# Interleaving of the output-gate projection with the Fourier branch, and the work split for the last modulation half

A Trainium2 kernel in Tile, reviewed for correctness before it was run.

## The reference

~~~python
import jax, jax.numpy as jnp
from jax import lax
import numpy as np
D_MODEL = 2048
BATCH = 1
SEQ = 128
DEPTH = 1
DEC_BATCH = 1
DEC_SEQ = 256
PAST_LEN = 128
GRID_W = 64
GLA_HEADS = 4
GLA_DK = 128
GLA_DV = 256
GLA_KEY_WIDTH = GLA_HEADS * GLA_DK
GLA_VAL_WIDTH = GLA_HEADS * GLA_DV
GLA_RANK = 16
GLA_TAU = 16.0
FOURIER_GROUPS = 4
FOURIER_GROUP_DIM = 256
FOURIER_WIDTH = FOURIER_GROUPS * FOURIER_GROUP_DIM
IN_COLS = 2 * GLA_KEY_WIDTH + 2 * GLA_VAL_WIDTH + 2 * GLA_RANK + FOURIER_WIDTH
FFN_HIDDEN = ((8 * D_MODEL + 3 * 256 - 1) // (3 * 256)) * 256
N_MOD = 6
EPS = 1e-6
kernel_name = "hybrid_gla_fnet_diffusion_step"
def rmsnorm(x, g):
    xf = x.astype(jnp.float32)
    y = xf * lax.rsqrt(jnp.mean(xf * xf, axis=-1, keepdims=True) + EPS)
    return (y * g.astype(jnp.float32)).astype(x.dtype)
def gla_chunked(q, k, v, log_a, s0, n_chunks):
    bsz, nh, t, dk = q.shape
    dv = v.shape[-1]
    c = t // n_chunks
    qc = q.reshape(bsz, nh, n_chunks, c, dk)
    kc = k.reshape(bsz, nh, n_chunks, c, dk)
    vc = v.reshape(bsz, nh, n_chunks, c, dv)
    lc = log_a.reshape(bsz, nh, n_chunks, c, dk)
    b = jnp.cumsum(lc, axis=3)
    total = b[:, :, :, -1:, :]
    q_in = qc * jnp.exp(b)
    k_in = kc * jnp.exp(-b)
    k_out = kc * jnp.exp(total - b)
    mask = jnp.tril(jnp.ones((c, c), dtype=bool))
    att = jnp.where(mask, jnp.einsum('bhnid,bhnjd->bhnij', q_in, k_in), 0.0)
    o_intra = jnp.einsum('bhnij,bhnjv->bhniv', att, vc)
    decay = jnp.exp(total[:, :, :, 0, :])
    def step(state, xs):
        qi, ko, vi, dec = xs
        o = jnp.einsum('bhid,bhdv->bhiv', qi, state)
        state = state * dec[..., None] + jnp.einsum('bhid,bhiv->bhdv', ko, vi)
        return state, o
    xs = (jnp.moveaxis(q_in, 2, 0), jnp.moveaxis(k_out, 2, 0),
          jnp.moveaxis(vc, 2, 0), jnp.moveaxis(decay, 2, 0))
    s_fin, o_inter = lax.scan(step, s0, xs)
    o = o_intra + jnp.moveaxis(o_inter, 0, 2)
    return o.reshape(bsz, nh, t, dv), s_fin
def mixer(h, s0_f, s0_b, n_chunks, lw):
    bsz, t, _ = h.shape
    proj = h @ lw['w_in']
    splits = np.cumsum([GLA_KEY_WIDTH, GLA_KEY_WIDTH, GLA_VAL_WIDTH, GLA_VAL_WIDTH,
                        GLA_RANK, GLA_RANK]).tolist()
    q, k, v, g, lr_f, lr_b, fo = jnp.split(proj, splits, axis=-1)
    def heads(z, d):
        return z.astype(jnp.float32).reshape(bsz, t, GLA_HEADS, d).transpose(0, 2, 1, 3)
    qh = heads(q, GLA_DK) * (GLA_DK ** -0.5)
    kh = heads(k, GLA_DK)
    vh = heads(v, GLA_DV)
    la_f = heads(jax.nn.log_sigmoid((lr_f @ lw['w_a2_fwd'] + lw['b_a_fwd']).astype(jnp.float32)) / GLA_TAU, GLA_DK)
    la_b = heads(jax.nn.log_sigmoid((lr_b @ lw['w_a2_bwd'] + lw['b_a_bwd']).astype(jnp.float32)) / GLA_TAU, GLA_DK)
    o_f, s_f = gla_chunked(qh, kh, vh, la_f, s0_f.astype(jnp.float32), n_chunks)
    flip = lambda z: jnp.flip(z, axis=2)
    o_b, s_b = gla_chunked(flip(qh), flip(kh), flip(vh), flip(la_b), s0_b.astype(jnp.float32), n_chunks)
    o = o_f + flip(o_b)
    o = o * lax.rsqrt(jnp.mean(o * o, axis=-1, keepdims=True) + EPS)
    o = o * lw['gla_out_norm'].astype(jnp.float32)[None, :, None, :]
    o = o.transpose(0, 2, 1, 3).reshape(bsz, t, GLA_VAL_WIDTH)
    o = (o * jax.nn.silu(g.astype(jnp.float32))).astype(h.dtype)
    fg = fo.astype(jnp.float32).reshape(bsz, t, FOURIER_GROUPS, FOURIER_GROUP_DIM)
    f = jnp.fft.fft2(fg, axes=(1, 3), norm='ortho').real
    f = f.reshape(bsz, t, FOURIER_WIDTH).astype(h.dtype)
    gates = jax.nn.sigmoid(h @ lw['w_gate'] + lw['b_gate'])
    g_a, g_b = jnp.split(gates, 2, axis=-1)
    merged = g_a * (o @ lw['w_br_gla']) + g_b * (f @ lw['w_br_four'])
    return merged @ lw['w_out'], s_f, s_b
def layer(x, cond, s0_f, s0_b, n_chunks, lw):
    mod = jax.nn.silu(cond) @ lw['w_ada'] + lw['b_ada']
    sh1, sc1, ga1, sh2, sc2, ga2 = [m[:, None, :] for m in jnp.split(mod, N_MOD, axis=-1)]
    h = rmsnorm(x, lw['norm_pre_mix']) * (1.0 + sc1) + sh1
    m, s_f, s_b = mixer(h, s0_f, s0_b, n_chunks, lw)
    x = x + ga1 * rmsnorm(m, lw['norm_post_mix'])
    h = rmsnorm(x, lw['norm_pre_ffn']) * (1.0 + sc2) + sh2
    ff = (jax.nn.silu(h @ lw['w_ffn_gate']) * (h @ lw['w_ffn_up'])) @ lw['w_ffn_down']
    x = x + ga2 * rmsnorm(ff, lw['norm_post_ffn'])
    return x, s_f, s_b
def setup_inputs(seed: int = 0) -> dict:
    key = jax.random.key(seed)
    ks = jax.random.split(key, 32)
    f32 = jnp.float32
    nrm = lambda i, shape, s: (jax.random.normal(ks[i], shape, f32) * s)
    gain = lambda i, shape: 1.0 + 0.05 * jax.random.normal(ks[i], shape, f32)
    st_shape = (DEC_BATCH, DEPTH, GLA_HEADS, GLA_DK, GLA_DV)
    return {
        'x_prompt': nrm(0, (BATCH, SEQ, D_MODEL), 1.0),
        'x_sample': nrm(1, (DEC_BATCH, DEC_SEQ, D_MODEL), 1.0),
        'state_gla_fwd': nrm(2, st_shape, 1.0),
        'state_gla_bwd': nrm(3, st_shape, 1.0),
        'c': nrm(4, (DEC_BATCH, D_MODEL), 1.0),
        'c_ctx': nrm(5, (D_MODEL,), 1.0),
        'w_ada': nrm(6, (DEPTH, D_MODEL, N_MOD * D_MODEL), D_MODEL ** -0.5),
        'b_ada': nrm(7, (DEPTH, N_MOD * D_MODEL), 0.02),
        'norm_pre_mix': gain(8, (DEPTH, D_MODEL)),
        'norm_post_mix': gain(9, (DEPTH, D_MODEL)),
        'norm_pre_ffn': gain(10, (DEPTH, D_MODEL)),
        'norm_post_ffn': gain(11, (DEPTH, D_MODEL)),
        'w_in': nrm(12, (DEPTH, D_MODEL, IN_COLS), D_MODEL ** -0.5),
        'w_a2_fwd': nrm(13, (DEPTH, GLA_RANK, GLA_KEY_WIDTH), GLA_RANK ** -0.5),
        'b_a_fwd': nrm(14, (DEPTH, GLA_KEY_WIDTH), 0.1),
        'w_a2_bwd': nrm(15, (DEPTH, GLA_RANK, GLA_KEY_WIDTH), GLA_RANK ** -0.5),
        'b_a_bwd': nrm(16, (DEPTH, GLA_KEY_WIDTH), 0.1),
        'gla_out_norm': gain(17, (DEPTH, GLA_HEADS, GLA_DV)),
        'w_br_gla': nrm(18, (DEPTH, GLA_VAL_WIDTH, D_MODEL), GLA_VAL_WIDTH ** -0.5),
        'w_br_four': nrm(19, (DEPTH, FOURIER_WIDTH, D_MODEL), FOURIER_WIDTH ** -0.5),
        'w_gate': nrm(20, (DEPTH, D_MODEL, 2 * D_MODEL), D_MODEL ** -0.5),
        'b_gate': nrm(21, (DEPTH, 2 * D_MODEL), 0.02),
        'w_out': nrm(22, (DEPTH, D_MODEL, D_MODEL), D_MODEL ** -0.5),
        'w_ffn_gate': nrm(23, (DEPTH, D_MODEL, FFN_HIDDEN), D_MODEL ** -0.5),
        'w_ffn_up': nrm(24, (DEPTH, D_MODEL, FFN_HIDDEN), D_MODEL ** -0.5),
        'w_ffn_down': nrm(25, (DEPTH, FFN_HIDDEN, D_MODEL), FFN_HIDDEN ** -0.5),
    }
def reference(x_prompt, x_sample, state_gla_fwd, state_gla_bwd, c, c_ctx, w_ada, b_ada,
              norm_pre_mix, norm_post_mix, norm_pre_ffn, norm_post_ffn, w_in,
              w_a2_fwd, b_a_fwd, w_a2_bwd, b_a_bwd, gla_out_norm, w_br_gla, w_br_four,
              w_gate, b_gate, w_out, w_ffn_gate, w_ffn_up, w_ffn_down):
    ctx_chunks = x_prompt.shape[1] // GRID_W
    rows = x_sample.shape[1] // GRID_W
    bp = x_prompt.shape[0]
    zero_state = jnp.zeros((bp, GLA_HEADS, GLA_DK, GLA_DV), jnp.float32)
    cond_ctx = c_ctx[None, :]
    xp, xs = x_prompt, x_sample
    new_f, new_b = [], []
    for l in range(DEPTH):
        lw = dict(w_ada=w_ada[l], b_ada=b_ada[l], norm_pre_mix=norm_pre_mix[l],
                  norm_post_mix=norm_post_mix[l], norm_pre_ffn=norm_pre_ffn[l],
                  norm_post_ffn=norm_post_ffn[l], w_in=w_in[l], w_a2_fwd=w_a2_fwd[l],
                  b_a_fwd=b_a_fwd[l], w_a2_bwd=w_a2_bwd[l], b_a_bwd=b_a_bwd[l],
                  gla_out_norm=gla_out_norm[l], w_br_gla=w_br_gla[l], w_br_four=w_br_four[l],
                  w_gate=w_gate[l], b_gate=b_gate[l], w_out=w_out[l],
                  w_ffn_gate=w_ffn_gate[l], w_ffn_up=w_ffn_up[l], w_ffn_down=w_ffn_down[l])
        xp, s_f, s_b = layer(xp, cond_ctx, zero_state, zero_state, ctx_chunks, lw)
        new_f.append(s_f)
        new_b.append(s_b)
        xs, _, _ = layer(xs, c, state_gla_fwd[:, l], state_gla_bwd[:, l], rows, lw)
    new_state_gla_fwd = jnp.stack(new_f, axis=1)
    new_state_gla_bwd = jnp.stack(new_b, axis=1)
    return (xp, xs, new_state_gla_fwd, new_state_gla_bwd)
_drawn_inputs = setup_inputs
def setup_inputs(seed=0):
    import zlib
    import numpy as np
    out = dict(_drawn_inputs(seed))
    spreads = {}
    factors = {'state_gla_fwd': 6.813, 'state_gla_bwd': 6.951, 'gla_out_norm': 3.031, 'b_gate': 8.0}
    for name, (base, spread) in spreads.items():
        noise = np.random.default_rng([zlib.crc32(name.encode()), seed]).standard_normal(out[name].shape)
        drawn = base * np.exp(spread * noise) if base else spread * noise
        out[name] = __import__('jax').numpy.asarray(drawn.astype(out[name].dtype))
    for name, factor in factors.items():
        out[name] = (out[name] * factor).astype(out[name].dtype)
    return out
~~~

## The kernel before

This version passed the check below.

Parts that the change does not touch are left out, as marked.

~~~python
import math
from contextlib import ExitStack
import numpy as np
import concourse.bass as bass
import concourse.tile as tile
from concourse import mybir
from concourse._compat import with_exitstack
from concourse.masks import make_identity
F32 = mybir.dt.float32
F32R = mybir.dt.float32r
U32 = mybir.dt.uint32
U16 = mybir.dt.uint16
AF = mybir.ActivationFunctionType
ALU = mybir.AluOpType
PSUM = bass.MemoryType.PSUM
DRAM = bass.MemoryType.DRAM
ENG = mybir.EngineType
P = 128
D = 2048
KT = D // P
TC = 128
TL = 256
T = TC + TL
CH = 64
NH = 4
DK = 128
DV = 256
TAU = 16.0
EPS = 1e-6
FF = 5632
FT = FF // P
FC = 4
NFC = FT // FC
G = 1024
XU = 2
GD = 256
C_TRI = 0
C_MASK = 512
C_SELS = 640
C_SELR = C_SELS + 2
C_COEF = C_SELR + 64
C_SEL3 = C_COEF + 2
HC, HL = TC // 2 + 1, TL // 2 + 1
HT = HC + HL
HO = TC // 2 - 1 + TL // 2 - 1
C_CR = C_SEL3 + 96
D_CE, D_CS = 0, 129
D_CB = D_CS + 128
D_TA = D_CB + 4 * 129
D_TB = D_TA + HT
D_SA = D_TB + HT
D_SB = D_SA + HL
ND = D_SB + HC
NC = C_CR + ND
# ... lines 55 to 96 left out
def tile_step(ctx: ExitStack, tc: tile.TileContext, a, o):
    nc = tc.nc
    PE, ACT, DVE, POOL, SP = nc.tensor, nc.scalar, nc.vector, nc.gpsimd, nc.sync
    ctx.enter_context(nc.allow_non_contiguous_dma(reason="small column loads"))
    const = ctx.enter_context(tc.tile_pool(name="const", bufs=1))
    actp = ctx.enter_context(tc.tile_pool(name="actp", bufs=1))
    wp = ctx.enter_context(tc.tile_pool(name="wp", bufs=4))
    dram = ctx.enter_context(tc.tile_pool(name="dram", bufs=1, space=DRAM))
    cond = const.tile([P, KT, 2], F32, name="cond")
    SP.dma_start(cond, a["cond"])
    eps_t = const.tile([P, 1], F32, name="eps_t")
    ones = const.tile([P, P], F32, name="ones")
    POOL.memset(eps_t, EPS)
    POOL.memset(ones, 1.0)
    ident = const.tile([P, P], F32, name="ident")
    make_identity(nc, ident)
    cols = const.tile([P, 6, KT], F32, name="cols_b")
    norms = const.tile([P, 4, KT], F32, name="norms")
    bgate = const.tile([P, 32], F32, name="bgate")
    gnorm = const.tile([P, 8], F32, name="gnorm")
    mods = const.tile([P, 6, KT, 2], F32, name="mods")
    bsc1 = const.tile([P, 2, KT], F32, name="bsc1")
    msx = const.tile([P, 3], F32, name="msx")
    coef = const.tile([P, 32], F32, name="coef")
    selr = const.tile([P, 64], F32, name="selr")
    tmp1 = const.tile([P, 1], F32, name="tmp1")
    ctx.enter_context(tc.manual_schedule(engines={ENG.PE, ENG.Activation, ENG.DVE, ENG.Pool}))
    segs = ((0, TC, 0), (TC, T, 1))
    def alloc_A():
        return tuple(actp.tile([P, KT, T], F32R, tag=f"A_{n}", name=f"A_{n}") for n in ("hi", "lo"))
    def alloc_r(t, name):
        return tuple(actp.tile([P, 8, T], F32R, tag=f"{t}_{n}", name=f"{name}_{n}") for n in ("hi", "lo"))
    def halves(t):
        tl = [actp.tile([P, 8, T], F32, tag=f"{t}_{n}", name=f"{t}{n}") for n in ("hi", "lo")]
        return lambda k: tl[k // 8][:, k % 8, :], tl
    def two(w, i):
        return [w[i, 0], w[i, 1]]
    srcs = [a["w_v"][k] for k in range(KT)]
    QK = (4, 5, 6, 7, 2, 3)
    GF, FO0 = 22, 24
    for i in QK:
        srcs += two(a["w_in"], i)
    kinds = {}
    for i in range(32):
        srcs += two(a["w_gate"], i)
        if i >= FO0:
            g, kh = divmod(i - FO0, 2)
            for n in range(2):
                kinds[len(srcs)] = f"p{n}"
                srcs.append(a["w_in"][16 + 2 * g + n, kh])
    mix_order, n_b = [], 0
    for i in range(8):
        k = (0, 1, 1, 2, 1, 2, 1, 2)[i]
        mix_order += [("o", i)] + [("b", n_b + j) for j in range(k)]
        n_b += k
    for i in range(KT):
        mix_order.append(("a", i))
        if i % 2 == 0 and n_b < KT:
            mix_order.append(("b", n_b))
            n_b += 1
    for b, i in mix_order:
        if b == "o":
            srcs += two(a["w_in"], 8 + i)
        elif b == "b":
            kinds[len(srcs)] = "fold"
            srcs.append(a["w_br_four"][i])
        else:
            srcs.append(a["w_br_gla"][i])
    for i in range(KT):
        srcs += two(a["w_out"], i)
    HEAD = 3
    ffn_order = [(kind, 0, j) for j in range(FC) for kind in "gu"]
    def down_src(c, n, kh):
        return a["w_d"][c, 2 * n : 2 * n + 2, :, 512 * kh : 512 * kh + 512].rearrange("i p x -> p i x")
    first = [two(a["w_" + kind], j) for kind, _, j in ffn_order[:HEAD]]
    srcs += [f[g] for g in range(2) for f in first]
    for kind, _, j in ffn_order[HEAD:]:
        srcs += two(a["w_" + kind], j)
    srcs = iter(enumerate(srcs))
    raws, ready = [], []
    def load(raw=None):
        n, src = next(srcs, (0, None))
        if src is not None:
            kind = kinds.get(n)
            if kind == "p0":
                raw = fold_in[0].tile([P, G], F32, tag="rp0", name="rp0")
            elif raw is None:
                raw = wp.tile([P, G], F32, tag="raw", name="raw", bufs=2)
# ... lines 185 to 187 left out
    def fold(raw):
        ws = fold_in[0].tile([P, 2, 4, P], F32, tag="ws", name="ws")
        w = raw.rearrange("p (g i c) -> p i g c", g=4, i=2)
        DVE.tensor_add(ws[:, 0], w[:, 0], w[:, 1])
        DVE.tensor_sub(ws[:, 1], w[:, 1], w[:, 0])
        return ws.rearrange("p i g c -> p (i g c)")
    half_done = []
    def split(at=None, eng=DVE, hold=False, defer=None):
        if raws:
# ... lines 197 to 200 left out
            if kind == "p1":
                r0 = first_of.pop()
                ws = fold_in[0].tile([P, G], F32, tag="ws", name="ws")
                DVE.tensor_add(ws, r0, raw)
                DVE.tensor_sub(r0, r0, raw)
                for x in (ws, r0):
                    hi, lo = (wp.tile([P, G], F32R, tag=t, name=t, bufs=4) for t in ("whi", "wlo"))
# ... lines 208 to 211 left out
            hi, lo = (
                p.tile([P, G], F32R, tag=t, name=n, bufs=b)
                for n, (p, t, b) in zip(("whi", "wlo"), at or ((wp, "whi", 4), (wp, "wlo", 4)))
            )
            if pairs:
                raw = fold(raw)
            def rest():
# ... lines 219 to 221 left out
                ready.append((hi, lo))
            if pairs and hold:
                half_done.append(rest)
            else:
                rest()
    def settle():
        if half_done:
            half_done.pop()()
    def push(at=None, eng=DVE, hold=False):
        if not raws:
            load()
        split(at, eng, hold)
    def take():
        return ready.pop(0)
    def grab(hold=False):
        w = take()
        push(hold=hold)
        return w
    def step(side):
        if side is not None:
            next(side, None)
    def gemm(dst, w, x, kts, n=P, n0=0, k0=0, first=True, last=True):
        for k in range(kts):
            for j, (wi, xi) in enumerate(((0, 0), (0, 1), (1, 0))):
# ... lines 246 to 249 left out
    def proj(pool, x, dst, side=None):
        p = pool.tile([P, T], F32, tag="mm", name="pmm")
        for g in range(2):
# ... lines 253 to 255 left out
            step(side)
    def paced(gen, rate):
        due = 0.0
        while True:
# ... lines 260 to 281 left out
    def rows(pool, dst, r, bufs=2):
        dg = pool.tile([P, T], F32, tag="sq", name="diag", bufs=bufs)
# ... lines 284 to 286 left out
    hf_d = dram.tile([P, KT, T], F32, name="hf_d")
    hT = alloc_A()
    psm = ctx.enter_context(tc.tile_pool(name="psm", bufs=3, space=PSUM))
    pss = ctx.enter_context(tc.tile_pool(name="pss", bufs=5, space=PSUM))
    with ExitStack() as s:
        pa = s.enter_context(tc.tile_pool(name="pa", bufs=1))
        spad = pa.tile([P, KT, 32], F32, name="spad")
        POOL.memset(spad, 0.0)
        pb = s.enter_context(tc.tile_pool(name="pb", bufs=2))
        slabs = {}
        def load_slab(kb):
            slabs[kb] = [pb.tile([P, KT // 2, 256], F32, tag="slab", name="slab", bufs=5) for _ in range(2)]
# ... lines 299 to 301 left out
        def load_w(kb):
            load()
            xraw[kb] = pb.tile([P, XU * P], F32, tag="xraw", name="xraw", bufs=2)
            SP.dma_start(xraw[kb], a["w_x"][kb])
        def split_w(kb, defer):
            hi, lo = (wp.tile([P, G], F32R, tag=n, name=n, bufs=4) for n in ("whi", "wlo"))
# ... lines 308 to 324 left out
        cst = pa.tile([P, 2], F32, name="cstA")
# ... lines 326 to 329 left out
        wlr = pa.tile([P, KT, 32], F32, name="wlr")
# ... lines 331 to 348 left out
        scr = actp.tile([P, 8, T], F32, tag="B_lo", name="scr")
        pv = [psm.tile([P, 512], F32, tag="mm", name="pv") for _ in range(3)]
        pv += [pss.tile([P, 512], F32, tag="side", name="pv") for _ in range(3)]
        pgm = pss.tile([P, 512], F32, tag="side", name="pgm")
        pgv, pmod = pgm[:, 0:256], pgm[:, 256:264]
        px = pss.tile([P, T], F32, tag="side", name="px")
# ... lines 355 to 377 left out
        xacc = [pa.tile([P, T], F32, name=f"xacc{u}") for u in range(XU)]
        lracc = pa.tile([P, T], F32, name="lracc")
        def flush(acc, first, dst=None):
            if first:
                DVE.tensor_copy(acc, px)
            else:
                DVE.tensor_add(dst if dst is not None else acc, acc, px)
        def xprod(u, kb, w):
            def mm():
                for j, (x_, w_) in enumerate(passes(w)):
                    PE.matmul(px, w_[:, u * P : (u + 1) * P], hT[x_][:, kb, :], start=j == 0, stop=j == 2)
            return mm, lambda dst=None: flush(xacc[u], kb == 0, dst)
        def lrprod(kb):
            def mm():
                for q in range(4):
                    PE.matmul(
# ... lines 394 to 399 left out
        qs = [pa.tile([P, T], F32, name=f"qsA{n}") for n in range(2)]
# ... lines 401 to 413 left out
        r0 = pa.tile([P, 3], F32, name="r0")
# ... lines 415 to 418 left out
        ev = pb.tile([P, 256], F32, tag="ev", name="ev")
# ... lines 420 to 422 left out
        rstd = pa.tile([P, T], F32, name="rstdA")
        prev = None
        for kb in range(KT):
# ... lines 426 to 430 left out
            if kb == KT - 1:
                load()
                pre = pb.tile([P, KT // 2, 256], F32, tag="slab", name="pre", bufs=5).rearrange("p a b -> p (a b)")
                for n in range(2):
                    load(pre[:, G * n : G * n + G])
            wait = kb in (1, 2)
            if kb and not wait:
                gemv(kb)
            todo = []
# ... lines 440 to 457 left out
            if kb:
                ev = pb.tile([P, 256], F32, tag="ev", name="ev")
# ... lines 460 to 478 left out
            for lo, hi, c in segs:
# ... lines 480 to 483 left out
                if kb == 0:
                    ACT.activation(
                        hT[0][:, kb, lo:hi], xr[:, lo:hi], AF.Identity,
                        bias=mods[:, 0, kb, c : c + 1], scale=mods[:, 1, kb, c : c + 1],
                    )
            flushes[1]()
            if kb:
                split_act(hT[0][:, kb, :], hT[1][:, kb, :], hf)
            else:
                ACT.copy(rstd, px)
                DVE.tensor_sub(hT[1][:, kb, :], hf, hT[0][:, kb, :].bitcast(F32))
            if kb:
                if not wait:
                    vprod(kb - 1, prev[0], (1,))
                pe_x(2)
# ... lines 499 to 509 left out
        qk = actp.tile([P, 8, T], F32, tag="C_hi", name="qk")
# ... lines 511 to 516 left out
        vr = [actp.tile([P, 3, 1024], F32R, tag=t, name="vr") for t in ("B_hi", "B_lo")]
        for t in range(3):
            vprod(KT - 1, prev[0], range(3), (t,))
            if t < XU:
                mm, fl = xprod(t, KT - 1, prev[1])
                mm()
                fl(qk[:, t, :])
            for g in range(2):
# ... lines 525 to 530 left out
    adap = ctx.enter_context(tc.tile_pool(name="adap", bufs=1))
    cpad = []
    def ada_rest(todo):
        for m in todo:
            for half in range(2):
                acc = adap.tile([P, 2, 1024], F32, tag="adacc", name="adacc")
                by_pe = (m, half) == (todo[-1], 1)
                if by_pe:
                    while not cpad:
                        yield
                    pr = pss.tile([P, 256], F32, tag="side", name="pr")
                    def fetch_w(k):
                        w = adap.tile([P, 1024], F32, tag="adaw", name="adaw", bufs=2)
                        SP.dma_start(w, a["w_ada"][m - 2, half, k])
                        return w
                    ws = [fetch_w(0)]
                    for k in range(KT):
                        if k < KT - 1:
                            ws.append(fetch_w(k + 1))
                        w = ws.pop(0)
                        for j in range(4):
                            PE.matmul(
                                pr[32 * j : 32 * j + 32, :], cpad[0][:, k, :], w[:, j * 256 : (j + 1) * 256],
                                start=k == 0, stop=k == KT - 1,
                            )
                        yield
                for k in range(0 if by_pe else KT):
                    w = adap.tile([P, 1024], F32, tag="adaw", name="adaw", bufs=2)
                    SP.dma_start(w, a["w_ada"][m - 2, half, k])
                    for c in range(2):
                        if k == 0:
                            DVE.tensor_scalar_mul(acc[:, c, :], w, cond[:, k, c : c + 1])
                        else:
                            DVE.scalar_tensor_tensor(
                                acc[:, c, :], w, cond[:, k, c : c + 1], acc[:, c, :], op0=ALU.mult, op1=ALU.add,
                            )
                    yield
                if not by_pe:
                    yield
                    pr = pss.tile([P, 256], F32, tag="side", name="pr")
                    for c in range(2):
                        for j in range(4):
                            PE.matmul(
                                pr[32 * j : 32 * j + 32, :], selr[:, 32 * c : 32 * c + 32],
                                acc[:, c, j * 256 : (j + 1) * 256], start=c == 0, stop=c == 1,
                            )
                ev = acc[:, 0, 0:256]
                ACT.copy(ev, pr)
                yield
                pt = pss.tile([P, 2, P], F32, tag="side", name="ptm")
                for b in range(2):
                    PE.transpose(pt[:, b, :], ev[:, b * P : (b + 1) * P], ident)
                src = pt.rearrange("p b (j r) -> p j b r", r=32)
                mh = mods[:, m, 8 * half : 8 * half + 8, :]
                for c in range(2):
                    DVE.tensor_copy(mh[:, :, c].rearrange("p (j b) -> p j b", b=2), src[:, :, :, c])
                bc = lambda v: v[:, 8 * half : 8 * half + 8].unsqueeze(2).to_broadcast([P, 8, 2])
                DVE.tensor_add(mh, mh, bc(bsc1[:, 1, :] if m == 4 else cols[:, m, :]))
                w1 = {2: 1, 4: 2, 5: 3}.get(m)
                if w1 is not None:
                    DVE.tensor_mul(mh, mh, bc(norms[:, w1, :]))
    gates_d = dram.tile([32, P, T], F32, name="gates_d")
    qT, kT = qk[:, 0:4, :], qk[:, 4:8, :]
    def on(t, h):
        return qk[:, h:8:4, t * P : (t + 1) * P]
    rate = [1.0]
    ada_gen = ada_rest((2, 3, 4))
    ada = paced(ada_gen, rate)
    mid = ctx.enter_context(ExitStack())
    pk = mid.enter_context(tc.tile_pool(name="pk", bufs=1))
    wnr = pk.tile([P, 8, KT], F32, name="wnr")
    def gate_unit(i, side):
        def dst(p):
            g = pk.tile([P, T], F32, tag="gz", name="gz", bufs=2)
            ACT.activation(g, p, AF.Identity, bias=bgate[:, i : i + 1])
            SP.dma_start(gates_d[i], g)
        proj(psm, hT, dst, side)
    with ExitStack() as s:
        pg = s.enter_context(tc.tile_pool(name="pg", bufs=1))
        cg = actp.tile([P, 8 * T], F32R, tag="C_lo", name="cg")
        tri, a2, lr = cg[:, 0:512], cg[0:98, 768:1792], cg[0:98, 7 * T : 8 * T]
        part = pg.tile([P, 512], F32R, name="a2part")
        raw3 = [pg.tile([P, 768], F32, tag=t, name="raw3") for t in ("la", "lah", "lal")]
# ... lines 614 to 620 left out
        mask = pg.tile([P, 2, CH], U32, name="mask")
        ss = pg.tile([P, 3, 4], F32, name="ss")
# ... lines 623 to 626 left out
        def column(n):
            src = a["w_in"][16 + n // 2, n % 2].rearrange("p (k c) -> p k c", c=P)[:, :, 0]
            POOL.dma_start(wnr[:, n // 2, 8 * (n % 2) : 8 * (n % 2) + 8], src)
        def gla():
            def split2(tags, src):
                out = [pg.tile([P, src.shape[1], src.shape[2]], F32R, tag=t, name="part") for t in tags]
                split_act(*out, src)
                return out
            def mm3(dst, w, x, first, last):
                for j, (wi, xi) in enumerate(((0, 0), (0, 1), (1, 0))):
                    PE.matmul(dst, w[wi], x[xi], start=first and j == 0, stop=last and j == 2)
            for h in range(NH):
                vh = [[v[:, t, h * DV : (h + 1) * DV] for v in vr] for t in range(3)]
                kr = pss.tile([P, 3, P], F32, tag="side", name="kr")
                for t in range(3):
                    PE.transpose(kr[:, t, :], kT[:, h, t * P : (t + 1) * P], ident)
                krs = pg.tile([P, 3, P], F32, tag="krs", name="krs")
                ACT.copy(krs, kr)
                att = pg.tile([P, 3, P], F32, tag="att", name="att")
# ... lines 646 to 650 left out
                for d in range(2):
                    s0.append(pg.tile([P, 1, DV], F32, tag=f"s0{d}", name="s0"))
# ... lines 653 to 656 left out
                z = [pss.tile([P, n, 2, P], F32, tag="side", name="z") for n in (2, 1)]
# ... lines 658 to 663 left out
                la = pg.tile([P, 3, 2, P], F32, tag="la", name="la")
# ... lines 665 to 671 left out
                lah, lal = (pg.tile([P, 3, 2, P], F32R, tag=t, name=t) for t in ("lah", "lal"))
# ... lines 673 to 677 left out
                for d in range(2):
                    bT = pss.tile([P, T], F32, tag="side", name="bT")
# ... lines 680 to 685 left out
                    sx = pss.tile([P, 2, P], F32, tag="side", name="sx")
# ... lines 687 to 690 left out
                    eb = pg.tile([P, T], F32, tag=f"eb{d}", name="eb")
                    ACT.activation(eb, bT, AF.Exp)
                    ki = pg.tile([P, T], F32, tag=f"ki{d}", name="ki")
                    ACT.activation(ki, bT, AF.Exp, scale=-1.0)
                    ko = pg.tile([P, 2, P], F32, tag=f"ko{d}", name="ko")
                    ACT.activation(ko, sx, AF.Exp)
                    qi = pg.tile([P, T], F32, tag=f"qi{d}", name="qi")
# ... lines 698 to 702 left out
                    kc = pg.tile([P, 3, CH], F32, tag=f"kc{d}", name="kc")
                    DVE.tensor_mul(kc, chunks(ki)[:, :, d, :], tot.to_broadcast([P, 3, CH]))
                    dc = pg.tile([P, 1], F32, tag=f"dc{d}", name="dc")
# ... lines 706 to 715 left out
                for d in range(2):
                    ats.append(pss.tile([P, 3, CH], F32, tag="side", name="at"))
# ... lines 718 to 720 left out
                cr = pss.tile([P, 3, CH], F32, tag="side", name="cr")
# ... lines 722 to 733 left out
                am = pg.tile([P, 3, CH], F32, tag="am", name="am")
# ... lines 735 to 751 left out
                apt = pg.tile([P, 2, 3, P], F32R, tag="la", name="ap")
# ... lines 753 to 755 left out
                qpt = [pg.tile([P, 2, 3, P], F32R, tag=t, name="qp") for t in ("lah", "lal")]
# ... lines 757 to 760 left out
                S = {}
                for d in range(2):
                    for n in range(2):
                        t = n * (1 + d)
                        dl = pss.tile([P, DV], F32, tag="side", name="dl")
                        mm3(dl, [k[:, n, :] for k in kp[d]], vh[t], True, True)
                        new = pg.tile([P, 1, DV], F32, tag=f"S{d}{n}", name="S")
# ... lines 768 to 776 left out
                for t in range(3):
                    po = pss.tile([P, DV], F32, tag="side", name="po")
# ... lines 779 to 784 left out
                    junk = pg.tile([P, DV], F32, tag="krs", name="junk")
                    ACT.activation(junk, po, AF.Square, accum_out=ss[:, t, h : h + 1])
                    yield
            rs = pg.tile([P, 3, 4], F32, name="rs")
# ... lines 789 to 798 left out
        plr = pss.tile([P, T], F32, tag="side", name="plr")
# ... lines 800 to 825 left out
    four_d = dram.tile([KT, P, T], F32, name="four_d")
    with ExitStack() as s:
        pf_ = s.enter_context(tc.tile_pool(name="pdft", bufs=1))
        pw = 448
        cd = pf_.tile([P, ND], F32, name="cd")
        SP.dma_start(cd, a["consts"][:, C_CR:NC])
        d2 = pf_.tile([P, 2 * pw], F32R, name="d2")
        nyq = pf_.tile([P, 2, P], F32, name="nyq")
        POOL.memset(nyq, 0.0)
        bn = pf_.tile([P, HT], F32, name="bn")
        sx = s.enter_context(ExitStack())
        pxe = sx.enter_context(tc.tile_pool(name="pxe", bufs=1))
        fold_in.append(pxe)
        fx = actp.tile([P, 2, 4, T], F32, tag="C_lo", name="fx")
        def fetch(b):
            SP.dma_start(fx[:, b % 2], hf_d[:, 4 * b : 4 * b + 4, :])
        fetch(0)
        fetch(1)
        xe = pxe.tile([P, KT, 2, HT], F32R, name="xe")
        xo = alloc_r("B", "xo")
        wn4 = pxe.tile([P, G], F32, tag="ws", name="wn4")[:, 0 : 32 * KT].rearrange("p (k c) -> p k c", c=32)
# ... lines 847 to 849 left out
        bnp = pss.tile([P, HT], F32, tag="side", name="bnp")
# ... lines 851 to 878 left out
        cl = actp.tile([P, 6 * pw + HT], F32R, tag="C_lo", name="edT")
# ... lines 880 to 884 left out
        def dft():
# ... lines 886 to 891 left out
            for g in range(4):
# ... lines 893 to 895 left out
                xc = [pf_.tile([P, 2, 2, P], F32, tag=f"xc{m}", name="xc") for m in range(2)]
                px = pss.tile([P, 2, 129], F32, tag="side", name="px")
# ... lines 898 to 901 left out
                py = pss.tile([P, 2, P], F32, tag="side", name="py")
# ... lines 903 to 912 left out
                for m, (x, part) in enumerate(((eT, even), (dT, odd))):
                    pp = pss.tile([P, HT], F32, tag="side", name="pp")
# ... lines 915 to 917 left out
            pn = pss.tile([P, HT], F32, tag="side", name="pn")
# ... lines 919 to 930 left out
        for i in range(FO0, 32):
            gate_unit(i, sd)
            g, kh = divmod(i - FO0, 2)
            if kh == 0:
                pfo = [psm.tile([P, 2 * n], F32, tag="mm", name="pfo") for n in (HT, HO)]
                fs[g] = [pf_.tile([P, n], F32, tag=f"fs{j}", name="fs") for j, n in enumerate((HT, HO))]
# ... lines 937 to 951 left out
        pc = s.enter_context(tc.tile_pool(name="pc", bufs=1))
        fold_in.append(pc)
        wn = pc.tile([P, D], F32R, name="wn")
        oT = alloc_r("B", "o")
        def nyq_weights():
            n = D // 2
            for h in range(2):
                wr = pc.tile([P, n], F32, tag="wr", name="wr")
# ... lines 960 to 973 left out
        gates, raw_gates = {}, []
        gorder = iter([u for u in mix_order if u[0] != "o"])
        def gate_of():
            u = next(gorder, None)
            if u is not None:
                b, i = u
                g = pc.tile([P, T], F32, tag="gate", name="gate", bufs=4)
                SP.dma_start(g, gates_d[i + (16 if b == "b" else 0)])
                y = None
                if b == "a":
                    y = pc.tile([P, T], F32, tag="yb", name="yb", bufs=4)
                    SP.dma_start(y, four_d[i])
                gates[u] = g, y
                raw_gates.append(g)
            if raw_gates and (u is None or len(raw_gates) > 1):
                g = raw_gates.pop(0)
                ACT.activation(g, g, AF.Sigmoid)
        def gcol(p, i):
            pt = pss.tile([P, T], F32, tag="side", name="pt")
            for t in range(3):
                PE.transpose(pt[:, t * P : (t + 1) * P], on(t, i // 2)[:, i % 2, :], ident)
            g = pc.tile([P, T], F32, tag="gs", name="gs")
# ... lines 996 to 998 left out
        def four(i):
            w = grab(hold=True)
            d = pc.tile([P, 2, HT], F32, tag="fd", name="fd")
            y = pc.tile([P, T], F32, tag="yb", name="y", bufs=4)
            for m, x in enumerate((eT, dT)):
                pf = (pss if m else psm).tile([P, 512], F32, tag="side" if m else "mm", name="pf")
                for k in range(4):
                    c = slice(512 * m + k * P, 512 * m + (k + 1) * P)
                    PE.matmul(pf[:, 0 : 2 * HT], w[0][:, c], x[k], start=k == 0, stop=False)
                    PE.matmul(pf[:, 0:HT], w[1][:, c], x[k][:, 0:HT], start=False, stop=m == 1 and k == 3)
                if m == 0:
                    PE.matmul(pf[:, 0:HT], wn[0:96, i * P : (i + 1) * P], pnr[0:96], start=False, stop=True)
                ACT.copy(d[:, m], pf[:, HT : 2 * HT])
                DVE.tensor_add(d[:, m], d[:, m], pf[:, 0:HT])
# ... lines 1013 to 1022 left out
        def side():
            while True:
                next(df, None)
                for _ in range(2):
                    next(nw, None)
                next(ada, None)
                yield
        sd = side()
        mT, late = None, []
        for b, i in mix_order:
            if b == "o":
                rate[0] = 0.25
                if i == 1:
                    gate_of()
                proj(psm, hT, lambda p: gcol(p, i), sd)
                if i == 1:
                    gate_of()
                rate[0] = 0.0
                continue
            if b == "b":
                four(i)
            else:
                if mT is None:
                    mT = alloc_A()
                p = psm.tile([P, T], F32, tag="mm", name="pmm")
                gemm(p, grab(hold=True), oT, 8)
                g, y = gates.pop((b, i))
                DVE.tensor_mul(g, g, p)
# ... lines 1051 to 1054 left out
                late.append((mT[0][:, i, :], mT[1][:, i, :], y))
                step(sd)
            gate_of()
        split_act(*late.pop())
    mid.close()
    mg32, _ = halves("B")
    x1, x1t = halves("C")
    with ExitStack() as s:
        pe = s.enter_context(tc.tile_pool(name="pe", bufs=2))
        hid_of = lambda: tuple(
            pe.tile([P, FC, T], F32R, tag=f"hid_{n}", name=f"hid_{n}", bufs=1) for n in ("hi", "lo")
        )
        ep = [pe.tile([P, 512], F32, name=f"ep{n}", bufs=1) for n in range(6)]
        pd_stack = s.enter_context(ExitStack())
        pd = pd_stack.enter_context(tc.tile_pool(name="pd", bufs=2))
# ... lines 1070 to 1074 left out
        cpad.append(pd.tile([P, KT, 32], F32, name="cpad", bufs=1))
        POOL.memset(cpad[0], 0.0)
        ACT.copy(cpad[0][:, :, 0:2], cond)
        qs = [pd.tile([P, T], F32, tag=f"qs{n}", name="qs", bufs=1) for n in range(3)]
        def add_sq(total, src, first):
            sq = total if first else pd.tile([P, T], F32, tag="sq", name="sq")
            ACT.activation(sq, src, AF.Square)
            return None if first else sq
        def wout(p, i):
            sq0 = add_sq(qs[0], p, i == 0)
# ... lines 1085 to 1089 left out
            else:
                DVE.tensor_add(qs[0], qs[0], sq0)
                pr = pd.tile([P, T], F32, tag="pr", name="pr")
                DVE.tensor_mul(pr, mg32(i), x1(i))
                DVE.tensor_add(qs[1], qs[1], pr)
                DVE.tensor_add(qs[2], qs[2], sq2)
        def wout_last(p, i):
            sq0, sq2 = (pd.tile([P, T], F32, tag="sq", name="sq") for _ in range(2))
            pr = pd.tile([P, T], F32, tag="pr", name="pr")
# ... lines 1099 to 1101 left out
            ACT.activation(sq2, mg32(i), AF.Square)
            return sq0, pr, sq2
        rate[0] = 1.3
        spare_h = {-4: ((pe, "hid_hi", 1), (pe, "hid_lo", 1)), -2: ((pe, "S0", 1), (pe, "S1", 1))}
        spare_w = ((adap, "adaw", 2), (adap, "adaw", 2))
        raw2 = None
        for i in range(KT):
            p = psm.tile([P, T], F32, tag="mm", name="pmm")
            for g in range(2):
                n = 2 * i + g - 2 * KT
                if n < -6:
                    w = grab()
                else:
                    w = take()
                    if raw2 is None:
                        raw2 = adap.tile([P, 2, G], F32, tag="adacc", name="raw2")
# ... lines 1118 to 1126 left out
                    if n == -4:
                        load(raw2[:, 1, :])
                gemm(p, w, mT, 8, k0=8 * g, first=g == 0, last=g == 1)
                if g:
                    if i < KT - 1:
                        wout(p, i)
                    else:
                        last3 = wout_last(p, i)
                step(ada)
            if i == KT - 4:
                for _ in ada_gen:
                    pass
        E0, S0, S12 = (pss.tile([P, 2, 3, 64], F32, tag="side", name="pst") for _ in range(3))
        def wide_sum(dst, *src):
            for t in range(3):
                for n, x in enumerate(src):
                    PE.matmul(
                        dst[:, t, :], x[:, t * P : (t + 1) * P], ones[:, 0:64], start=n == 0, stop=n == len(src) - 1,
                    )
        r = pd.tile([P, 2, 3], F32, name="r12", bufs=1)
        u = pd.tile([P, 2, 3], F32, name="u12", bufs=1)
        prow, prow2 = (pss.tile([P, T], F32, tag="side", name="prow") for _ in range(2))
# ... lines 1149 to 1153 left out
        hp = [psm.tile([P, T], F32, tag="mm", name="pmm") for _ in range(HEAD - 1)]
# ... lines 1155 to 1157 left out
        wide_sum(E0[:, 0], qs[0])
        wide_sum(S0[:, 0], last3[0])
        narrow_warm(4)
        DVE.tensor_copy(u[:, 0, :], E0[:, 0, :, 0])
        DVE.tensor_mul(last3[1], mg32(KT - 1), x1(KT - 1))
        for n in (1, 2):
            DVE.tensor_add(qs[n], qs[n], last3[n])
            wide_sum(S12[:, n - 1], qs[n])
            if n == 1:
                DVE.tensor_add(u[:, 0, :], u[:, 0, :], S0[:, 0, :, 0])
        rsqrt(r[:, 0, :], u[:, 0, :], 1.0 / D)
        rows2(prow, 0)
# ... lines 1170 to 1174 left out
        def res_m(k):
            t1s[k] = pd.tile([P, T], F32, tag="t1", name="t1", bufs=3)
# ... lines 1177 to 1179 left out
        hp.insert(0, pss.tile([P, T], F32, tag="side", name="pmm"))
# ... lines 1181 to 1190 left out
        zt = [pss.tile([P, T], F32, tag="side", name="z") for _ in range(2)]
        zx = psm.tile([P, T], F32, tag="mm", name="zx")
# ... lines 1193 to 1246 left out
        x1_d = dram.tile([P, KT, T], F32, name="x1_d")
# ... lines 1248 to 1250 left out
        pf = s.enter_context(tc.tile_pool(name="pf", bufs=1))
        slots = [t[:, n, :] for t, k in (
            (actp.tile([P, 3, G], F32, tag="C_hi", name="u012"), 3), (actp.tile([P, 3, G], F32, tag="C_lo", name="u345"), 3),
            (adap.tile([P, 2, G], F32, tag="adacc", name="u67"), 2),
        ) for n in range(k)]
        spare = pf.tile([P, G], F32, name="spare")
        lraw = actp.tile([P, 3, G], F32, tag="B_hi", name="lraw")
        left = actp.tile([P, 3, G], F32R, tag="B_lo", name="left")
# ... lines 1259 to 1261 left out
        sums_d = dram.tile([16, P, 512], F32, name="sums_d")
        dt = {}
        def d_tiles():
            if dt:
                return
            w = actp.tile([P, 3, G], F32, tag="B_hi", name="dw")
# ... lines 1268 to 1273 left out
        s_tiles = [pe.tile([P, 8, P], F32R, tag=f"S{n}", name="S", bufs=1) for n in range(2)]
        s_tiles += [pf.tile([P, 8, P], F32R, name=f"S{n}") for n in range(2, 5)]
        s_tiles.append(left[:, 2, :].rearrange("p (a c) -> p a c", c=P))
        def Hx(t, k0):
            return [x[:, k0 : k0 + 8, t * P : (t + 1) * P] for x in h2]
        S1, S2, S4 = (s_tiles[2 * n : 2 * n + 2] for n in range(3))
# ... lines 1280 to 1299 left out
        LAST = NFC - 1
# ... lines 1301 to 1317 left out
        steps += [("D", NFC - 1, 2 * n + k) for n in d_order for k in range(2)]
        def gu_src(kind, c, half, i):
            return a["w_" + kind][FC * c : FC * c + FC, half, :, 256 * i : 256 * i + 256].rearrange("n p x -> p n x")
        def src_of(kind, c, i):
# ... lines 1322 to 1324 left out
        STREAM = ("C", "G", "D", "DC", "DG")
# ... lines 1326 to 1348 left out
        def load_more(kept=1):
            while pairs and out_now[0] < 3:
                e, src = pairs.pop(0)
                n_raw[0] += 1
                if n_raw[0] % 3:
                    e[3] = wp.tile([P, G], F32, tag="raw", name="raw", bufs=2)
                else:
                    e[3] = pf.tile([P, G], F32, tag="raw", name="raw")
# ... lines 1357 to 1374 left out
        def split_next():
# ... lines 1376 to 1382 left out
            hi, lo = (wp.tile([P, G], F32R, tag=t, name=t, bufs=4) for t in ("whi", "wlo"))
# ... lines 1384 to 1412 left out
        def ada_last():
            m = 5
            acc, wt = (adap.tile([P, 2, 512], F32, tag="adaw", name=n, bufs=2) for n in ("acc5", "w5"))
            for q in range(4):
# ... lines 1417 to 1430 left out
                prt = psm.tile([P, 2, P], F32, tag="mm", name="pr")
# ... lines 1432 to 1460 left out
        for kind, c, j in ffn_order[HEAD:]:
            p = psm.tile([P, T], F32, tag="mm", name="pmm")
# ... lines 1463 to 1466 left out
        pend += s3_parts
        def products(w, todo, by_tile=False):
            order = [(x, y) for x in ((0, 1),) for y in todo] if by_tile else [((0,), y) for y in todo] + [((1,), y) for y in todo]
            for ws, (dst, stat, mov, first, last, *more) in order:
# ... lines 1471 to 1485 left out
        pgu = [pss.tile([P, 512], F32, tag="side", name="pgu") for _ in range(5)]
# ... lines 1487 to 1498 left out
        def evict(c, kind):
            B = banks(c)
# ... lines 1501 to 1520 left out
        def turn_hid(dst, t, pool, tag):
            pt = pool.tile([P, FC, P], F32, tag=tag, name="ptr")
# ... lines 1523 to 1528 left out
        Q_DMA = ACT
# ... lines 1530 to 1568 left out
        PROD = ("p1", "p2", "p3", "p4", "p5", "p6", "p7", "q1", "q2", "q3")
# ... lines 1570 to 1579 left out
        def sums_back():
            psums.append(actp.tile([P, 6, 512], F32, tag="B_hi", name="psums"))
            w = [adap.tile([P, 2, 512], F32, tag="adaw", name="back", bufs=2) for _ in range(2)]
# ... lines 1583 to 1593 left out
        def sums_rest():
            psums.append(actp.tile([P, 6, 512], F32, tag="B_lo", name="psums"))
# ... lines 1596 to 1598 left out
        ssq = pf.tile([P, 3, 4], F32, name="ssq")
        r3 = pf.tile([P, 3], F32, name="r3")
# ... lines 1601 to 1611 left out
        for kind, c, i in steps:
            last_c = c == NFC - 1 and kind == "D"
            if last_c and hid_last is not None and x1b is None:
                while pend:
                    pend.pop(0)()
                x1b = actp.tile([P, KT, T], F32, tag="A_hi", name="x1b")
# ... lines 1618 to 1626 left out
            if kind == "D":
                w = grab2()
                n, kh = i // 2, i % 2
                if kh == 0:
# ... lines 1631 to 1634 left out
                    pd_tiles = {t: pool.tile([P, 512], F32, tag=tag, name="pdn") for t in ts}
# ... lines 1636 to 1655 left out
                if (c, i) == (NFC - 2, 6):
                    while pend:
                        pend.pop(0)()
                    hid_last = tuple(actp.tile([P, FC, T], F32R, tag=t, name="hidE") for t in ("C_hi", "C_lo"))
# ... lines 1660 to 1664 left out
            elif kind[0] == "D":
# ... lines 1666 to 1669 left out
                for n, stat, first, last in of_d[kind]():
                    if first:
                        d_bank[n] = psm.tile([P, 512], F32, tag="mm", name="pds")
# ... lines 1673 to 1677 left out
            else:
# ... lines 1679 to 1682 left out
                B = banks(c)
# ... lines 1684 to 1747 left out
        bk = [pss.tile([P, 512], F32, tag="side", name="bk") for _ in range(5)]
        bk += [psm.tile([P, 512], F32, tag="mm", name="bk") for _ in range(3)]
# ... lines 1750 to 1777 left out
        def turn(t, n):
            for j in range(4):
                dst, src = (x[:, j * P : (j + 1) * P] for x in (bk[turned_at[t][n]], unit(t, n)))
                PE.transpose(dst, src, ident)
        def residual(t, n, on_act=False, later=False):
            p = bk[turned_at[t][n]].rearrange("p (j c) -> p j c", j=4)
            x = x1b[:, 4 * n : 4 * n + 4, t * P : (t + 1) * P]
# ... lines 1785 to 1832 left out
def kernel(**inputs):
# ... lines 1834 to 1880 left out
    for n, v in d.items():
        v = np.ascontiguousarray(v)
        arrays[f"in_{n}"] = v
        args[n] = nc.dram_tensor(f"in_{n}", v.shape, _mybir.dt.from_np(v.dtype), kind="ExternalInput").ap()
    for n, shape in (("yT", (P, KT, T)), ("s", (2, NH, DK, DV))):
        outs[n] = nc.dram_tensor(f"out_{n}", shape, F32, kind="ExternalOutput").ap()
# ... lines 1887 to 1897 left out
~~~

## The change

The change schedules the gated output projection in half-units, so that the ten Fourier-branch units placed before the GLA-branch units are spread evenly between halves instead of bunching after whole projections. It also divides the last half of the modulation matrix between two engines: the vector engine accumulates the first eight contraction blocks while the tensor engine multiplies the other eight. Those eight weight blocks are streamed through slots of the FFN pool that are still idle at that point. Both partial results meet in one PSUM accumulator, and the pacing rate is retuned for the shorter generator.

~~~diff
--- before.py
+++ after.py
@@ -144,20 +144,21 @@
             for n in range(2):
                 kinds[len(srcs)] = f"p{n}"
                 srcs.append(a["w_in"][16 + 2 * g + n, kh])
     mix_order, n_b = [], 0
-    for i in range(8):
-        k = (0, 1, 1, 2, 1, 2, 1, 2)[i]
-        mix_order += [("o", i)] + [("b", n_b + j) for j in range(k)]
-        n_b += k
+    for n in range(16):
+        mix_order.append(("o", n))
+        if n > 2 and n not in (8, 12, 15):
+            mix_order.append(("b", n_b))
+            n_b += 1
     for i in range(KT):
         mix_order.append(("a", i))
         if i % 2 == 0 and n_b < KT:
             mix_order.append(("b", n_b))
             n_b += 1
     for b, i in mix_order:
         if b == "o":
-            srcs += two(a["w_in"], 8 + i)
+            srcs.append(a["w_in"][8 + i // 2, i % 2])
         elif b == "b":
             kinds[len(srcs)] = "fold"
             srcs.append(a["w_br_four"][i])
         else:
@@ -528,34 +529,33 @@
                 load()
             if t:
                 split()
     adap = ctx.enter_context(tc.tile_pool(name="adap", bufs=1))
-    cpad = []
+    spare_at = []
     def ada_rest(todo):
         for m in todo:
             for half in range(2):
                 acc = adap.tile([P, 2, 1024], F32, tag="adacc", name="adacc")
-                by_pe = (m, half) == (todo[-1], 1)
-                if by_pe:
-                    while not cpad:
-                        yield
-                    pr = pss.tile([P, 256], F32, tag="side", name="pr")
-                    def fetch_w(k):
-                        w = adap.tile([P, 1024], F32, tag="adaw", name="adaw", bufs=2)
-                        SP.dma_start(w, a["w_ada"][m - 2, half, k])
-                        return w
-                    ws = [fetch_w(0)]
-                    for k in range(KT):
-                        if k < KT - 1:
-                            ws.append(fetch_w(k + 1))
+                by_pe = KT // 2 if (m, half) == (todo[-1], 1) else 0
+                ws = []
+                def fetch(k0):
+                    for n, t in enumerate(("hid_hi", "hid_lo", "S0", "S1")):
+                        w = spare_at[0].tile([P, G], F32, tag=t, name="adax", bufs=1)
+                        SP.dma_start(w, a["w_ada"][m - 2, half, k0 + n])
+                        ws.append(w)
+                def rounds(pr, k0):
+                    for k in range(k0, k0 + 4):
                         w = ws.pop(0)
                         for j in range(4):
                             PE.matmul(
-                                pr[32 * j : 32 * j + 32, :], cpad[0][:, k, :], w[:, j * 256 : (j + 1) * 256],
-                                start=k == 0, stop=k == KT - 1,
+                                pr[32 * j : 32 * j + 32, :], spare_at[1][:, k, :], w[:, j * 256 : (j + 1) * 256],
+                                start=k == by_pe, stop=False,
                             )
+                if by_pe:
+                    while not spare_at:
                         yield
-                for k in range(0 if by_pe else KT):
+                    fetch(by_pe)
+                for k in range(by_pe or KT):
                     w = adap.tile([P, 1024], F32, tag="adaw", name="adaw", bufs=2)
                     SP.dma_start(w, a["w_ada"][m - 2, half, k])
                     for c in range(2):
                         if k == 0:
@@ -563,18 +563,26 @@
                         else:
                             DVE.scalar_tensor_tensor(
                                 acc[:, c, :], w, cond[:, k, c : c + 1], acc[:, c, :], op0=ALU.mult, op1=ALU.add,
                             )
+                    if by_pe and k == 4:
+                        pr = pss.tile([P, 256], F32, tag="side", name="pr")
+                        rounds(pr, by_pe)
+                        fetch(by_pe + 4)
                     yield
-                if not by_pe:
+                yield
+                if m == todo[-1]:
                     yield
+                if by_pe:
+                    rounds(pr, by_pe + 4)
+                else:
                     pr = pss.tile([P, 256], F32, tag="side", name="pr")
-                    for c in range(2):
-                        for j in range(4):
-                            PE.matmul(
-                                pr[32 * j : 32 * j + 32, :], selr[:, 32 * c : 32 * c + 32],
-                                acc[:, c, j * 256 : (j + 1) * 256], start=c == 0, stop=c == 1,
-                            )
+                for c in range(2):
+                    for j in range(4):
+                        PE.matmul(
+                            pr[32 * j : 32 * j + 32, :], selr[:, 32 * c : 32 * c + 32],
+                            acc[:, c, j * 256 : (j + 1) * 256], start=c == 0 and not by_pe, stop=c == 1,
+                        )
                 ev = acc[:, 0, 0:256]
                 ACT.copy(ev, pr)
                 yield
                 pt = pss.tile([P, 2, P], F32, tag="side", name="ptm")
@@ -1030,14 +1038,18 @@
         sd = side()
         mT, late = None, []
         for b, i in mix_order:
             if b == "o":
+                g = i % 2
+                if g == 0:
+                    po = psm.tile([P, T], F32, tag="mm", name="pmm")
+                gemm(po, grab(), hT, 8, k0=8 * g, first=g == 0, last=g == 1)
+                if g:
+                    gcol(po, i // 2)
+                if i in (1, 3):
+                    gate_of()
                 rate[0] = 0.25
-                if i == 1:
-                    gate_of()
-                proj(psm, hT, lambda p: gcol(p, i), sd)
-                if i == 1:
-                    gate_of()
+                step(sd)
                 rate[0] = 0.0
                 continue
             if b == "b":
                 four(i)
@@ -1071,11 +1083,12 @@
             SP.dma_start(
                 x1t[q // 2][:, 4 * (q % 2) : 4 * (q % 2) + 4, :], a["xT"][:, 4 * q : 4 * q + 4, :],
             )
         ACT.activation(tmp1, eps_t, AF.Sqrt)
-        cpad.append(pd.tile([P, KT, 32], F32, name="cpad", bufs=1))
-        POOL.memset(cpad[0], 0.0)
-        ACT.copy(cpad[0][:, :, 0:2], cond)
+        cpad = pd.tile([P, KT, 32], F32, name="cpad", bufs=1)
+        POOL.memset(cpad, 0.0)
+        ACT.copy(cpad[:, :, 0:2], cond)
+        spare_at.extend([pe, cpad])
         qs = [pd.tile([P, T], F32, tag=f"qs{n}", name="qs", bufs=1) for n in range(3)]
         def add_sq(total, src, first):
             sq = total if first else pd.tile([P, T], F32, tag="sq", name="sq")
             ACT.activation(sq, src, AF.Square)
@@ -1100,9 +1113,9 @@
             for lo, hi, c in segs:
                 ACT.mul(mg32(i)[:, lo:hi], p[:, lo:hi], mods[:, 2, i, c : c + 1])
             ACT.activation(sq2, mg32(i), AF.Square)
             return sq0, pr, sq2
-        rate[0] = 1.3
+        rate[0] = 1.25
         spare_h = {-4: ((pe, "hid_hi", 1), (pe, "hid_lo", 1)), -2: ((pe, "S0", 1), (pe, "S1", 1))}
         spare_w = ((adap, "adaw", 2), (adap, "adaw", 2))
         raw2 = None
         for i in range(KT):
~~~

## The check

The check is the build for the chip, then a run in the instruction-level simulator with its race detector on. The run must end, and the outputs must be finite and agree with the reference within bounds. The ways it can end:

A. it passes
B. a data race: two accesses to the same memory (SBUF, PSUM or DRAM) that nothing orders, a PSUM bank conflict among them
C. a semaphore race: a wait that different increments can meet, or an increment or clear that is not ordered with a wait and can change what the wait sees
D. deadlock or hang: instructions wait on each other for ever, whether the build finds the cycle, the simulator stops, or the run times out
E. NaN or inf turns up in an output or on the way
F. wrong values: finite, but they differ from the reference by more than the check allows
G. a read of memory that was never written or still holds another tile's data, or an access out of bounds
H. the build refuses the kernel: no space, an operand or instruction that the hardware rules do not allow, or a check of the builder such as low-precision accumulation
I. the chip stops the program with an error

## The review, before the run

**Weight stream against consumers.** `srcs` and the mix loop both walk `mix_order`, so they stay aligned.
- The "o" entries take `a["w_in"][8 + i // 2, i % 2]` for n = 0..15, the same sixteen slabs in the same relative order.
- The condition `n > 2 and n not in (8, 12, 15)` gives 13 − 3 = 10 folds, as the old table did. The "a" loop still adds b10..b15.
- `kinds[len(srcs)] = "fold"` is set just before its append, so it marks the right index. The first fold is still fifth in the stream, so the pool that `fold_in[0]` names at its split is unchanged.

**Open accumulation in `po`.**
- The even half opens the group with `first=g == 0`, and the odd half closes it.
- `four` may run in between. It takes one `psm` tile for m = 0 and a `pss` tile for m = 1. With `psm` bufs=3, `po` plus `pf` fit, and each tile has its own bank. A `start` in `pf` therefore cannot clear the bits of `po`: the Trainium skill's PSUM page limits the cleared region to the output's own bank and quadrants.
- `gcol(po, i // 2)` passes the old unit index.

**Side generators.** There is still one `step(sd)` per half.
- Four steps precede `four(0)`, as before, so `df` is equally advanced when eT, dT and `pnr` are read.
- `nw` gets two calls per step. Old b8 came after 16 steps; new b8 comes after o13, which is 14 steps or 28 calls.
- The first half of `wn` must be ready by b0, after 8 calls. The second half has the same loop body, so about 16 calls should suffice. The body is not shown, so this is strong but indirect evidence.

**Gates.** `gate_of` runs at i = 1 and i = 3. The second call sees two raw gates and applies the sigmoid to b0's gate before `four(0)`. The order of the non-"o" units is unchanged, so the `gate` and `yb` rotations (4 buffers each) are too.

**Split modulation half.**
- `by_pe` is 8 for (4, 1). The DVE loop covers k = 0..7. PE covers 8..11 and then 12..15 through two `fetch`/`rounds` pairs. Every k is used once, and `ws` goes 4, 0, 4, 0.
- `start=k == by_pe` opens each 32-row quadrant of `pr` at k = 8. Later matmuls, including the `selr` reductions with `start=c == 0 and not by_pe`, accumulate, and `stop=c == 1` ends the group.
- Rows agree: columns 0 and 1 of `cpad` and the selector both put condition c in row 32j + c.
- `cpad` is zeroed by POOL and then filled by ACT before `spare_at.extend([pe, cpad])`. No unwritten column is read.

**Borrowed slots.**
- `adax` is 4096 bytes per partition. The `hid_*` slots need 6144 and S0/S1 need 4096, so no slot grows.
- The second `fetch` is coded after the first `rounds`, so each DMA waits on PE reads already ahead of it in PE order. SP is outside the manual schedule.
- Weight splits enter `hid_*` at n = −4 (i = 14) and S0/S1 at n = −2 (i = 15). `for _ in ada_gen` drains the generator at the end of i = 12. `raw2` takes `adacc` at n = −6 (i = 13), also after the drain.

**PSUM held by the generator.** `pr` is taken at k == 4 and kept over several yields, but only inside the wout loop, whose accumulator comes from `psm`. `E0` and the other `pss` users come after the drain. One of five slots is held, plus `ptm`.

**Pacing.** For m = 2 and m = 3 the yield count stays 18 per half, and the calls made before wout are unchanged, so `mods[:, 2]` is as ready as before. For m = 4 the counts are 19 and 11, or 30, against 26 × 1.25 = 32.5 calls. The drain covers any shortfall.

**Numerics.** The modulation sum is only regrouped in fp32. The output projection keeps its passes and order.

**Least trusted place.** The hidden `nyq_weights` body against the earlier b units, followed by slot order around `adax`.

A 0.89, B 0.02, C 0.01, D 0.03, E 0.005, F 0.015, G 0.015, H 0.01, I 0.005

Forecast: A

## The result

The version passed the check. It also gave the right result on a Trainium2 chip.

## Which parts matter

Each of these was run through the same check:

- the change without its part at lines 553 to 576 (from `pr[32 * j : 32 * j + 32, :], cpad[0][:, k, :], w[:, j * 256 : (j + 1) `) of the kernel before: gave wrong values ("output 0 (1, 128, 2048): relative error 2.883e-01 (under 2e-2 is asked for); farthest at (0, 7, 1511): 1.6453659534454346 for 5.681210994720459 / output 1 (1, 256, 2048): relative error 2.851e-01 (under 2e-2 is asked for); farthest at (0, 54, 1103): -2.5725369453430176 for 1.8690850734710693 / output 2 (1, 1, 4, 128, 256): relative error 3.035e-06 (under 2e-2 is asked for); farthest at (0, 0, 3, 66, 54): 70.77324676513672 for 70.77350616455078")

## Why

**What the runs settle.** The whole change passed and gave the right result on a Trainium2 chip. With the part at lines 553 to 576 put back to its old text, the check found wrong values: outputs 0 and 1 were off by 2.883e-01 and 2.851e-01, while output 2, a state, stayed at 3.035e-06.

Read against the diff, that mixed text breaks the last modulation half of `ada_rest`. `by_pe` is now 8, and the old `range(0 if by_pe else KT)` is therefore empty. `fetch` is never called, the old `yield` turns `rounds` into a generator that nothing calls, and `if not by_pe` skips the reduction. `ACT.copy(ev, pr)` is then left with the `pr` of the previous half. The wrong columns belong to `m == 4`, the FFN scale, which explains why the state is untouched. This account is a reconstruction; the failing text was not printed.

**The split sum.** The DVE loop `for k in range(by_pe or KT)` covers k = 0..7 of the last half. `fetch(by_pe)` and `fetch(by_pe + 4)` bring in 8..11 and 12..15, and `ws.pop(0)` hands them out in order. Each of the sixteen blocks enters once.

`start=k == by_pe` opens the accumulation at k = 8 in each 32-row quadrant. The reduction of `acc` then adds to it because of `start=c == 0 and not by_pe`. Keeping the old `start=c == 0` would have cleared the written-bits, and the eight blocks from PE would have been overwritten (not run).

**The borrowed slots.** `adax` needs 4096 bytes per partition. The `hid_*` slots hold 6144 and `S0`/`S1` hold 4096, so it fits.

The second `fetch` is written after `rounds(pr, by_pe)`, so each slot's next write follows PE reads that come earlier in code order. The weight splits that use these slots start at n = −4, which is i = 14. The loop `for _ in ada_gen` ends the generator at i = 12, and `raw2` takes `adacc` only from i = 13. A drain placed later could have set the two uses of a slot against each other (not run).

**The accumulator held over yields.** The `pr` of the last half is allocated only once `spare_at` is filled, inside the output loop, whose own accumulator comes from `psm`. It is finished before `E0` and the others take all five `pss` slots.

**The half-unit projection.** `po` stays open while `four` may run. `pf` for m = 0 takes another `psm` tile, so two of three slots are in use and its `start` acts on another bank.

`srcs` and the consuming loop both walk `mix_order`. The order of the slabs, folds and gates among themselves is unchanged, and the ten folds keep their count. One more or one fewer "b" entry would have changed where the remaining folds fall, but both walks would have followed it (not run).

**Steps before the Fourier units.** `four(0)` still comes after four steps. Units b1 to b9 now come one or two steps earlier than before: b8 after 14 steps instead of 16. The second half of `wn` must be ready by b8.

**Not settled.** Most of the bodies of `nyq_weights` and `paced`, and the calls of `settle`, are left out. That `wn` is ready by b8 therefore rests on the passing run. No run isolates the new `mix_order`, the gate calls or the rate of 1.25.

## On a chip

The Trainium skill's page "PSUM — Partial Sum Buffer" says the chip does not guard its accumulation rules: a cleared written-bit gives wrong numbers and no error, so the long-open groups in `po` and `pr` need a comparison of values on the chip. That comparison was made for this version and the result was right. How much timing margin remains in the borrowed slots is shown by nothing here.

## The review in hindsight

The forecast was right. The deciding steps were the count over k, "Every k is used once", and the reading of `start=c == 0 and not by_pe` as continuing the group that k = 8 opened. The run with lines 553 to 576 put back agrees that this part must move together with the new `by_pe`. The slot argument, "Weight splits enter `hid_*` at n = −4 (i = 14)" against the drain at the end of i = 12, closed the other serious risk.

One step was thinner than it looked. Under side generators the review compared old and new positions for b0 and b8 only. Counting the new `mix_order` shows that every unit from b1 to b9 moves earlier by one or two steps. Of these, b8 is the first that needs the second half of `wn`, so the conclusion stands. The estimate "about 16 calls should suffice" rested on a body mostly left out above, and the review marked it as indirect.

## What to carry to other kernels

When a reduction is split between two engines that meet in one PSUM accumulator, list every block index once and check that, of the matmuls of that accumulation, only the first one issued into each bank and quadrant carries `start`. Treat the loop range, the fetches and the flags as one edit: here the new range value with the old loop and reduction text gave errors of about 0.29. When a pool's idle slots are borrowed, find the trip at which the owner first writes them and the line that forces the borrower to finish before it.
